# A change to a kernel

A Trainium2 kernel in raw Bass. Each change is traced through the code before it is run; then its result is given, and at the end why.

## The inputs

From the reference program:

~~~python
D_MODEL = 1024
BATCH = 1
SEQ = 512
DEPTH = 2
MEM_LEN = 256
HEAD_DIM = 64
DIFF_HEADS = 4
DIFF_QK = 32
DIFF_V = 2 * DIFF_QK
MLA_HEADS = 4
MLA_Q_RANK = 256
MLA_KV_RANK = 128
MLA_NOPE = 64
MLA_ROPE = 32
MLA_V = 64
SWA_Q_HEADS = 8
SWA_KV_HEADS = 2
SWA_GROUP = SWA_Q_HEADS // SWA_KV_HEADS
SWA_WINDOW = 128
D_MIX = DIFF_HEADS * DIFF_V + MLA_HEADS * MLA_V + SWA_Q_HEADS * HEAD_DIM
IN_SIZES = [DIFF_HEADS * 2 * DIFF_QK, DIFF_HEADS * 2 * DIFF_QK, DIFF_HEADS * DIFF_V,
            MLA_Q_RANK, MLA_KV_RANK, MLA_ROPE,
            SWA_Q_HEADS * HEAD_DIM, SWA_KV_HEADS * HEAD_DIM, SWA_KV_HEADS * HEAD_DIM]
D_IN = sum(IN_SIZES)
IN_SPLITS = [int(v) for v in np.cumsum(IN_SIZES)[:-1]]
X_HEADS = 4
X_HEAD_DIM = D_MODEL // X_HEADS
D_FF = -(-8 * D_MODEL // (3 * 256)) * 256
N_ALIBI = DIFF_HEADS + SWA_Q_HEADS
QBLK = 128
ROPE_THETA = 10000.0
EPS = 1e-6
N_MEM = 256
MIX_HALF = D_MODEL // 2
A_HEADS = 4
A_HEAD_DIM = MIX_HALF // A_HEADS
PAD_MULTIPLE = 2048
def setup_inputs(seed=0):
    out = dict(first_inputs(seed))
    for name, value in second_inputs(seed + 1).items():
        if name != "x":
            out[name + "_2"] = value
    return out
def setup_inputs(seed=0):
    import zlib
    import numpy as np
    out = dict(_drawn_inputs(seed))
    spreads = {}
    factors = {'diff_head_g': 2.928,
     'mla_q_norm_g': 8.0,
     'mla_kv_norm_g': 8.0,
     'g_x_pre': 3.226,
     'g_x_post': 2.923,
     'g_ffn_pre': 2.871,
     'g_ffn_post': 3.966,
     'mem_norm_g_2': 8.0,
     'mix_norm_g_2': 4.55,
     'xattn_norm_g_2': 8.0,
     'mlp_norm_g_2': 4.621,
     'ev_q_norm_g_2': 8.0,
     'ev_k_norm_g_2': 8.0,
     'ev_conv_b_2': 3.495,
     'ev_gate_a_b_2': 8.0,
     'ev_gate_x_b_2': 8.0,
     'od_scale_2': 4.84,
     'xa_q_norm_g_2': 8.0,
     'xa_k_norm_g_2': 8.0}
    for name, (base, spread) in spreads.items():
        noise = np.random.default_rng([zlib.crc32(name.encode()), seed]).standard_normal(out[name].shape)
        drawn = base * np.exp(spread * noise) if base else spread * noise
        out[name] = __import__('jax').numpy.asarray(drawn.astype(out[name].dtype))
    for name, factor in factors.items():
        out[name] = (out[name] * factor).astype(out[name].dtype)
    return out
~~~

## The kernel

This version passes the check below. Parts that the changes do not touch are left out, as marked.

~~~python
# ... lines 1 to 5 stand in the diff
F32 = mybir.dt.float32
F32R = mybir.dt.float32r
I32 = mybir.dt.int32
ACT = mybir.ActivationFunctionType
ALU = mybir.AluOpType
AX_X = mybir.AxisListType.X
P = 128
S = 512
TB = S // P
D = 1024
KD = D // P
DEPTH = 2
MEM = 256
MB = MEM // P
EPS = 1e-6
LOWEST = -3.0e38
MASKED = 1.0e30
DIFF_HEADS, DIFF_QK, DIFF_V = 4, 32, 64
MLA_HEADS, MLA_NOPE, MLA_ROPE, MLA_V = 4, 64, 32, 64
MLA_QK = MLA_NOPE + MLA_ROPE
MLA_Q_RANK, MLA_KV_RANK = 256, 128
SWA_HEADS, SWA_KV, SWA_D, SWA_W = 8, 2, 64, 128
N_ALIBI = DIFF_HEADS + SWA_HEADS
X_HEADS, X_D = 4, 256
D_FF = 2816
D_FF_2 = 4096
MIX = 512
RG_C = 8.0
CONV = 4
POOL_WINDOWS = (2, 4, 8, 16)
SLOPES = [2.0 ** (-8.0 * (i + 1) / N_ALIBI) for i in range(N_ALIBI)]
ROPE_HALF = MLA_ROPE // 2
LATENT = MLA_Q_RANK + MLA_KV_RANK + MLA_ROPE
TILE = 1024
STAGES = 3
SPLITS = 4
AHEAD = SPLITS - 1
C_AQ, C_AK, C_AV, C_CQ, C_CKV, C_KR, C_SQ, C_SK, C_SV = 0, 256, 512, 768, 1024, 1152, 1184, 1696, 1824
def pieces(n, most):
    return [(i, min(most, n - i)) for i in range(0, n, most)]
def chunk_columns(start, count, width=P):
    return [((start + width * m, width),) for m in range(count)]
DIFF_FEATURES = chunk_columns(C_AQ, 2) + chunk_columns(C_AK, 2)
SWA_FEATURES = [((C_SQ + 64 * j, 64), (C_SQ + 64 * (j + 4), 64)) for j in range(4)] + chunk_columns(C_SK, 1)
MIX_VALUES = ((C_AV, 256), (C_SV, 128))
MIX_LATENT = ((C_CQ, LATENT),)
FF_HALVES = pieces(D_FF // P, D_FF // P // 2)
FF2_HALVES = pieces(D_FF_2 // P, D_FF_2 // P // 2)
BANDS = [(max(t - 1, 0), min(t + 1, TB - 1) - max(t - 1, 0) + 1) for t in range(TB)]
def ffn_columns(a, n):
    return [c for m in range(a, a + n) for c in (((P * m, P),), ((D_FF + P * m, P),))]
class Product:
    def __init__(self, key, weights, layer, k, outs, src, data, leave, width=S, k0=0, src0=0, group=4, blocks=0, per=2,
                 **more):
        self.key, self.weights, self.layer, self.k, self.k0 = key, weights, layer, k, k0
        self.src, self.data, self.src0, self.leave, self.width, self.blocks = src, data, src0, leave, width, blocks
        self.norm, self.gain, self.post = more.get("norm"), more.get("gain"), more.get("post")
        self.x_old, self.x_new = more.get("x_old"), more.get("x_new")
        self.half, self.after, self.made = more.get("half", 0), more.get("after"), more.get("made")
        self.tiles = []
        if blocks:
            self.n_out = blocks
            n = sum(w for _, w in outs)
            for c, kn in pieces(k, per):
                self.tiles.append(dict(c=c, kn=kn, cols=tuple(outs), m0=0, g=blocks, n=n, last=c + kn == k, group=0))
        else:
            self.n_out = len(outs)
            for gi, (m0, g) in enumerate(pieces(len(outs), group)):
                cols = tuple(c for o in outs[m0:m0 + g] for c in o)
                rows = TILE // (P * g)
                first = k % rows
                for c, kn in ([(0, first)] if first else []) + [(first + a, b) for a, b in pieces(k - first, rows)]:
                    self.tiles.append(dict(c=c, kn=kn, cols=cols, m0=m0, g=g, n=P * g, last=c + kn == k, group=gi))
        for tile in self.tiles:
            tile["product"] = self
    def bank_freed(self, m):
        if self.leave in ("add_x", "window"):
            return "x_new", (self.x_new, m + (self.half if self.leave == "window" else 0))
        return "left_a" if self.leave in ("wide", "ffn_first", "gate") else "left_v", (self.key, m)
class Attend:
    def __init__(self, key, kind, units, lag, ready, l=0, which=0, pair=1):
        self.key, self.kind, self.units, self.lag, self.ready, self.l, self.which = key, kind, units, lag, ready, l, which
# ... lines 88 to 100 left out
        self.key, self.product, self.dst, self.heads, self.width = key, product, dst, heads, width
        self.gain, self.scale, self.made = gain, scale, made
        self.chunks = [c for h in heads for c in h]
class Schedule:
    def __init__(self):
        self.steps, self.tiles, self.bank, self.before = [], [], {}, {}
# ... lines 107 to 113 left out
    def step(self, *what):
        self.steps.append(what)
# ... lines 116 to 148 left out
    def run_product(self, p, norm=None, beside=None, banks=None, cut=None, after=None):
        n = 0
        if norm:
            first = p.tiles[3]
            cut = {3: [(0, 1), (1, first["g"] - 1)]}
        for n, part in self.product(p, banks, cut, norm):
            if norm and n == 2:
                self.roots(norm)
            if norm and n == 3 and part[0] == 0:
                continue
            if after:
                after(n, part)
            if beside:
                next(beside, None)
# ... lines 163 to 234 left out
        after = self.last_tile()
# ... lines 236 to 250 left out
    def mem_keys(self, key, which, l, data, banks):
        w = ("w_xkv", "xa_w_kv_2")[which]
        p = Product((key, "keys"), w, l, KD, chunk_columns(0, KD), key, data, "mem_k", MEM, group=2, made=which)
        for _ in self.product(p, banks):
            yield
        if which == 1:
            self.head_freed = [None] * 4
            for h in range(0, X_HEADS, 2):
                heads = [[2 * i, 2 * i + 1] for i in (h, h + 1)]
                yield from self.head_norm(HeadNorm((key, "norm", h), (key, "keys"), "kT", heads, MEM, ("xa_k_norm_g_2", 2 * l), 1.0,
                                                   "v_mem"), banks)
    def mem_values(self, key, which, l, half, data, banks):
# ... lines 263 to 265 left out
        for _ in self.product(p, banks):
            yield
    def mem_job(self, key, which, l, gain, dest, halves, banks=(6, 7)):
        yield from self.mem_parts(key, which, gain, dest)
        yield from self.mem_keys(key, which, l, dest, banks)
        for half in range(halves):
            yield from self.mem_values(key, which, l, half, dest, banks)
    def head_norm(self, hn, banks=None):
        for c in hn.chunks:
            slot = self.head_turn % 4
            self.head_turn += 1
            self.head_slot[(hn.key, c)] = (slot, self.head_freed[slot])
            self.head_freed[slot] = ("summed", ("roots", hn.key))
        self.step("head_square", hn)
        yield
        self.take(("roots", hn.key), ("rooted", ("roots", hn.key)), banks)
        self.root_before[hn.key], self.last_root = self.last_root, hn.key
        self.diagonal((hn.key, 0))
        self.step("head_roots", hn)
        yield
        for h, chunks in enumerate(hn.heads):
            if h + 1 < len(hn.heads):
                self.diagonal((hn.key, h + 1))
            self.take(("spread", (hn.key, h)), ("left_v", (hn.key, chunks[-1])), banks)
            self.step("head_spread", hn, h)
    def with_head_norms(self, p, norm, norms):
        followers, due = [], []
        def after(n, part):
            nonlocal due
            for f in due:
                if next(f, "end") == "end":
                    followers.remove(f)
            if part[-1] in norms and p.tiles[n]["last"]:
                f = self.head_norm(norms[part[-1]])
                next(f)
                followers.append(f)
            due = list(followers)
        return after, followers
    def drain(self, followers):
        for f in followers:
            for _ in f:
                pass
def position_tables(s):
    s.step("pos_load")
    yield
    s.step("pos_split")
    yield
    s.step("pos_dist")
    yield
    s.step("pos_near")
    yield
    s.step("pos_angles")
def latents(s, l):
    s.step("lat_norm", l)
    yield
    for c in range(3):
        s.take(("lat", l, c), ("src_lo", (("lat", l), c)), (6, 7))
        s.step("lat_turn", l, c)
        yield
    waiting = []
    def heads(n):
        if n >= 0:
            s.take(("heads", l, n), ("turn_copy", ("heads", l, n)), (6, 7))
            s.step("heads", l, n)
    cut = {0: [(t, 1) for t in range(TB)]}
    q = Product(("q_up", l), "mla_w_q_up", l, 2, ((0, 384),), ("lat", l), "in", "q_up", blocks=TB)
    for n, part in s.product(q, (6, 7), cut):
        heads(part[0] - 1)
        yield
    kv = Product(("kv_up", l), "mla_w_kv_up", l, 1, ((0, 512),), ("lat", l), "in", "kv_up", src0=2, blocks=TB, per=1)
    for n, part in s.product(kv, (6, 7), cut):
        heads(TB + part[0] - 1)
        yield
    heads(2 * TB - 1)
def mem_factors(s, i):
    r = ("mem", i)
    s.run(r, KD, MEM, ("mem_tok", i), ("mem_rows", i), ["dve"] * KD)
    for c in range(KD):
        s.step("mem_square", r, i, c)
        if c % 2:
            yield
    s.roots(r)
    yield
    s.rows(r)
# ... lines 350 to 365 stand in the diff
    units = [dict(t=t, h=h, col=8 * t + 2 * h, turn=t, first=h == 0, finish=h == 3, width=S)
             for t in range(TB) for h in range(DIFF_HEADS)]
    s.attend(Attend(("diff_a", l), "diff", units, 2, ("left_v", (vals.key, TB - 1)), l), 5)
# ... lines 369 to 375 stand in the diff
    s.attend(Attend(("swa_a", l), "swa", units, 2, ("left_v", (swa.key, len(SWA_FEATURES) - 1)), l, pair=2), 14)
    s.fill_all()
    s.phase()
    steps = 17
    s.background.append(s.mem_job(("mem", 0, l, 0), 0, l, ("g_x_mem", KD * l), "halves", 1))
    units = [dict(t=t, h=h, col=4 * t + h, turn=t, first=h == 0, finish=h == 3, width=S)
             for t in range(TB) for h in range(MLA_HEADS)]
    mla = Attend(("mla_a", l), "mla", units, 2, ("turn_copy", ("heads", l, 2 * TB - 1)), l)
    s.attend(mla, steps)
    s.fill_all()
    turn = ("mix_o", l)
    s.turn_tokens(turn, range(KD), ("left_v", (mla.key, "finish", len(units) - 1)))
    s.phase()
    post, key = ("post", 1, l, "mix"), ("mem", 0, l, 1)
    s.run(post, KD, S, "rstd_tok", "rstd", ["dve"] * KD)
    out = Product(("w_out", l), "w_out", l, KD, chunk_columns(0, KD), turn, "in", "wide", gain=("g_mix_post", KD * l), post=post)
    s.run_product(out, None, s.mem_parts(key, 0, ("g_x_mem", KD * l), "mem"))
    s.background.append(s.mem_values(key, 0, l, 1, "mem", (6, 7)))
    s.fill(2)
    new, n = ("x", 1, l, "mix"), ("pre", 1, l, "x")
    s.post_norm(post, n, ("g_x_pre", KD * l), x, new, s.last_tile())
    return n, new
def add_to_x(s, p, n):
    for tile, part in s.product(p, cut={7: [(m, 1) for m in range(4)]}):
        i = s.last_tile()
        for c in {4: (0, 1), 5: (2, 3)}.get(tile, ()):
            s.step("chunk", n, c, i)
        if tile == 7:
            for c in {4: (4,), 5: (5,), 7: (6, 7)}.get(part[0], ()):
                s.step("chunk", n, c, i - 1 if c < 6 else i)
def cross(s, which, l, norm, x, next_gain, post_gain=None):
    w_q, w_o = (("w_xq", "w_xo"), ("xa_w_q_2", "xa_w_o_2"))[which]
    s.phase()
    q = Product(("xq", which, l), w_q, l, KD, chunk_columns(0, KD), norm, "in", "xq", norm=norm, made=which)
    ready = ("left_v", (q.key, KD - 1))
    if which == 0:
        s.run_product(q, norm)
    else:
        s.head_freed = [None] * 4
        norms = {m: HeadNorm((q.key, m), q.key, "qT", [[m - 3, m - 2], [m - 1, m]], S, ("xa_q_norm_g_2", 2 * l), X_D ** -0.5, "head_sq")
                 for m in (3, 7)}
        after, followers = s.with_head_norms(q, norm, norms)
        s.run_product(q, norm, after=after)
        s.drain(followers)
        ready = ("left_v", (norms[7].key, KD - 1))
    units = [dict(t=t, h=h, col=X_HEADS * t + h, turn=X_HEADS * t + h, first=True, finish=True, width=MEM)
             for t in range(TB) for h in range(X_HEADS)]
    a = Attend(("cross_a", which, l), "cross", units, 2, ready, l, which)
    s.attend(a)
    turn = ("cross_o", which, l)
    s.turn_tokens(turn, range(KD), ("left_v", (a.key, "finish", len(units) - 1)))
    new, n = ("x", 1 + which, l, "cross"), ("pre", 1 + which, l, "ffn")
    if which == 0:
        post = ("post", 1, l, "cross")
        s.run(post, KD, S, "rstd_tok", "rstd", ["dve"] * KD)
        out = Product(("xo", which, l), w_o, l, KD, chunk_columns(0, KD), turn, "in", "wide", gain=(post_gain, KD * l), post=post)
        s.run_product(out)
        s.post_norm(post, n, (next_gain, KD * l), x, new, s.last_tile())
    else:
        s.pre_norm(n, (next_gain, KD * l), new)
        add_to_x(s, Product(("xo", which, l), w_o, l, KD, chunk_columns(0, KD), turn, "in", "add_x", x_old=x, x_new=new), n)
    return n, new
def ffn(s, l, norm, x, next_n, next_gain):
    s.phase()
    post = ("post", 1, l, "ffn")
    for half, (a0, n) in enumerate(FF_HALVES):
        made = ("h", 1, l, half)
        p = Product(("ffn_in", l, half), "w_ffn_in", l, KD, ffn_columns(a0, n), norm, "in", "gate_up", norm=norm, made=made,
                    after=s.last_tile() if half else None)
        s.run_product(p, None if half else norm)
        if half:
            s.run(post, KD, S, "rstd_tok", "rstd", ["pool"] * (KD - 3) + ["dve"] * 3)
        p = Product(("ffn_out", l, half), "w_ffn_out", l, n, chunk_columns(0, KD), made, "h", "ffn_out" if half else "ffn_first",
                    k0=a0, gain=("g_ffn_post", KD * l), post=post)
        beside = iter(())
        if l == 0 and half == 0:
            s.step("mem_whole", 1)
            beside = mem_factors(s, 1)
        s.run_product(p, None, beside)
    new = ("x", 1, l, "ffn")
    s.post_norm(post, next_n, next_gain, x, new, s.last_tile())
    return next_n, new
def relu_mlp(s, l, norm, x, next_n):
    s.phase()
    for half, (a0, n) in enumerate(FF2_HALVES):
# ... lines 461 to 463 left out
        s.run_product(p, None if half else norm)
# ... lines 465 to 467 left out
        after = s.last_tile()
# ... lines 469 to 477 left out
        else:
            s.run_product(p)
    return next_n, x
def pool_mixer(s, l, norm, x):
    s.phase()
    key = ("mem", 1, l)
    memory = iter(s.mem_job(key, 1, l, ("mem_norm_g_2", 0), "mem", 0, None))
# ... lines 485 to 506 left out
    after = s.last_tile()
    sums(0)
    for c in range(KD):
# ... lines 510 to 518 left out
        if c >= 5:
            for _ in memory:
                pass
# ... lines 522 to 525 left out
    for _ in s.mem_values(key, 1, l, 1, "mem", None):
        pass
# ... lines 528 to 536 left out
def attention_and_lru(s, l, norm, x):
# ... lines 538 to 541 left out
    s.run_product(rg, norm)
    s.step("gate_src")
    for which, name in enumerate(("ev_gate_a_w_2", "ev_gate_x_w_2")):
# ... lines 545 to 558 left out
    after, followers = s.with_head_norms(qk, None, norms)
    s.run_product(qk, None, lru, after=after)
    s.drain(followers)
    v = Product(("v2", l), "ev_w_in_2", 0, KD, ((2 * MIX, MIX),), norm, "in", "v2", blocks=TB, norm=norm)
    s.run_product(v, None, lru)
    for _ in lru:
        pass
# ... lines 566 to 619 left out
        self.squared, self.rooted, self.small_a = (at[n] for n in self.NAMES[10:13])
        self.w_lo, self.src_lo, self.left_v, self.soft, self.x_new = (at[n] for n in self.NAMES[13:18])
        self.added_v, self.small_v, self.added_p, self.made_p = (at[n] for n in self.NAMES[18:22])
# ... lines 623 to 631 left out
        self.name, self.engine, self.counting, self.notes = name, engine, counting, notes
# ... lines 633 to 672 left out
    return t[:, 0:4, :].rearrange("p a (b c) -> p (a b) c", b=2)
class Tensors:
    def __init__(self, nc, ctx, dram, outT):
        self.dram, self.outT = dram, outT
        self.g_at, self.r_at, self.c_at = dram["gain_at"], dram["row_at"], dram["constant_at"]
        count = [0]
        def sb(space, name, shape, dt=F32):
            count[0] += 1
            return space.enter_context(nc.sbuf_tensor(f"{name}_{count[0]}", shape, dt))
        self.bank = [ctx.enter_context(nc.psum_tensor(f"bank{i}", [P, 512], F32)) for i in range(8)]
        self.xT = sb(ctx, "xT", [P, KD, S])
        self.in_hi = sb(ctx, "in_hi", [P, KD, S], F32R)
        self.in_lo = sb(ctx, "in_lo", [P, KD, S], F32R)
        self.wide = sb(ctx, "wide", [P, KD, S])
        self.stage = sb(ctx, "stage", [P, STAGES, TILE])
        self.w_hi = sb(ctx, "w_hi", [P, SPLITS, TILE], F32R)
        self.w_lo = sb(ctx, "w_lo", [P, SPLITS, TILE], F32R)
        self.squares = sb(ctx, "squares", [P, 2, S])
        self.sq_sum = sb(ctx, "sq_sum", [P, S])
        self.diagonal = sb(ctx, "diagonal", [P, 2, TB, P])
        self.head_roots = sb(ctx, "head_roots", [P, 4 * TB])
        self.mem_stage = sb(ctx, "mem_stage", [P, 2, MEM])
        self.kT = sb(ctx, "kT", [P, KD, MEM])
        self.v_mem = sb(ctx, "v_mem", [P, MB, D])
        self.rstd = sb(ctx, "rstd", [P, S])
        self.log_decay = sb(ctx, "log_decay", [P, 4, 4])
        self.sqrt_table = sb(ctx, "sqrt_table", [P, 1])
        self.rstd_tok = sb(ctx, "rstd_tok", [P, TB])
        self.root_tok = sb(ctx, "root_tok", [P, 4 * TB])
        self.mem_rstd = [sb(ctx, f"mem_rstd{i}", [P, MEM]) for i in range(2)]
        self.mem_rstd_tok = [sb(ctx, f"mem_rstd_tok{i}", [P, MB]) for i in range(2)]
        self.ident = sb(ctx, "ident", [P, P])
        self.ones = sb(ctx, "ones", [P, P])
        self.eps = sb(ctx, "eps", [P, 1])
        self.gains = sb(ctx, "gains", [P, dram["gains"].shape[1]])
        self.constants = sb(ctx, "constants", [P, dram["constants"].shape[1]])
        self.o_tok = in_rows(self.wide, TB)
        self.lat = self.v_mem[:, :, :].rearrange("p a b -> p (a b)")[:, 0:TB * LATENT].rearrange("p (t f) -> p t f", t=TB)
        self.head_tok = self.kT[:, :, :].rearrange("p a b -> p (a b)")[:, 0:2 * 384].rearrange("p (s f) -> p s f", s=2)
        self.gate, self.up = in_rows(self.kT, 4)[:, 0:2, :], in_rows(self.v_mem, 4)[:, 0:2, :]
        self.relu = self.gate
        self.mem_now = sb(ctx, "mem_now", [P, KD, MEM])
        self.exps, self.turned = {}, {}
        def attention(space, kind, depth, width):
            self.exps[kind] = sb(space, "exps", [P, depth, width])
            self.turned[kind] = sb(space, "turned", [P, 2, width])
        with ExitStack() as block1:
            self.dist = sb(block1, "dist", [P, TB, S])
            self.near = sb(block1, "near", [P, TB, 3 * P])
            self.cosines = sb(block1, "cosines", [P, TB, ROPE_HALF])
            self.sines = sb(block1, "sines", [P, TB, ROPE_HALF])
            self.rows = sb(block1, "rows", [P, dram["rows"].shape[1]])
            with ExitStack() as mix:
                self.qk = sb(mix, "qk", [P, 9, S])
                self.vals = sb(mix, "vals", [P, TB, 384])
                with ExitStack() as tables:
                    self.pos_row = sb(tables, "pos_row", [P, S], I32)
                    self.pos_hi = sb(tables, "pos_hi", [P, S], I32)
                    self.pos_lo = sb(tables, "pos_lo", [P, S], I32)
                    self.pos_tok = sb(tables, "pos_tok", [P, TB], I32)
                    self.tok_hi = sb(tables, "tok_hi", [P, TB], I32)
                    self.tok_lo = sb(tables, "tok_lo", [P, TB], I32)
                    self.posf = sb(tables, "posf", [P, TB])
                    self.tok_hif = sb(tables, "tok_hif", [P, TB])
                    self.tok_lof = sb(tables, "tok_lof", [P, TB])
                    self.t0 = sb(tables, "t0", [P, S])
                    self.t1 = sb(tables, "t1", [P, S])
                    self.ang = sb(tables, "ang", [P, TB, ROPE_HALF])
                    self.angle_turns = sb(tables, "angle_turns", [P, TB, ROPE_HALF])
                self.stats = sb(mix, "stats", [P, 5, 64])
                self.lam_all = sb(mix, "lam_all", [P, 8])
                self.lam_tmp = sb(mix, "lam_tmp", [P, 2, DIFF_QK])
                self.sink_e = sb(mix, "sink_e", [P, SWA_HEADS])
                self.hstat = sb(mix, "hstat", [P, 3, DIFF_HEADS])
                with ExitStack() as space:
                    attention(space, "diff", 6, S)
                with ExitStack() as heads:
                    self.q_mla = sb(heads, "q_mla", [P, MLA_HEADS, S])
                    self.v_mla = sb(heads, "v_mla", [P, TB, MLA_HEADS * MLA_V])
                    self.stats2 = sb(heads, "stats2", [P, 3, TB * MLA_HEADS])
# ... lines 753 to 758 stand in the diff
                        attention(space, "swa", 3, 3 * P)
                    with ExitStack() as space:
                        attention(space, "mla", 3, S)
                self.mem_hi1 = sb(mix, "mem_hi", [P, KD, MEM], F32R)
                self.mem_lo1 = sb(mix, "mem_lo", [P, KD, MEM], F32R)
        with ExitStack() as first:
            first.enter_context(nc.sbuf_tensor("block1_kept", [P, TB * S + TB * 3 * P + 2 * TB * ROPE_HALF
                                                               + dram["rows"].shape[1]], F32))
            with ExitStack() as space:
                self.qT = sb(space, "qT", [P, KD, S])
                self.x_stats = sb(space, "stats", [P, 2, TB * X_HEADS])
                self.x_inv = sb(space, "inv", [P, TB * X_HEADS])
                self.head_sq = sb(space, "head_sq", [P, 4, S])
                attention(space, "cross", 3, MEM)
            with ExitStack() as space:
                most = max(n for _, n in FF_HALVES)
                sb(space, "aside", [P, 352])
                self.h_hi1 = sb(space, "h_hi", [P, most, S], F32R)
                self.h_lo1 = sb(space, "h_lo", [P, most, S], F32R)
        with ExitStack() as space:
            most = max(n for _, n in FF2_HALVES)
            sb(space, "aside", [P, 368])
            self.h_hi2 = sb(space, "h_hi", [P, most, S], F32R)
            self.h_lo2 = sb(space, "h_lo", [P, most, S], F32R)
        with ExitStack() as space:
            self.mem_hi2 = sb(space, "mem_hi", [P, KD, MEM], F32R)
            self.mem_lo2 = sb(space, "mem_lo", [P, KD, MEM], F32R)
            self.h2 = sb(space, "h2", [P, 2, S])
            self.sums2 = sb(space, "sums2", [P, 2, 2, S])
        with ExitStack() as mix:
            self.qk2 = sb(mix, "qk", [P, 8, S])
            self.v2 = sb(mix, "v", [P, TB, MIX])
            self.rg = sb(mix, "rg", [P, 8, S])
            with ExitStack() as gates:
                self.xc_hi = sb(gates, "xc_hi", [P, 4, S], F32R)
                self.xc_lo = sb(gates, "xc_lo", [P, 4, S], F32R)
            self.log_count = sb(mix, "log_count", [P, TB, S])
            with ExitStack() as lru:
                self.tmp = sb(lru, "tmp", [P, 4, S])
            self.stats3 = sb(mix, "stats", [P, 4, TB * 4])
            attention(mix, "dil", 4, S)
    def gain(self, at, c=0, n=1):
        a = self.g_at[at[0]] + at[1] + c
        return self.gains[:, a:a + n]
    def constant(self, name, a=0, n=None):
        at, width = self.c_at[name]
        return self.constants[:, at + a:at + a + (width if n is None else n)]
    def row(self, name, a=0, n=None):
        at, width = self.r_at[name]
        return self.rows[:, at + a:at + a + (width if n is None else n)]
    def weights(self, tile):
        r, n = tile["i"] % SPLITS, tile["kn"] * tile["n"]
        return (w[:, r, 0:n].rearrange("p (k c) -> p k c", k=tile["kn"]) for w in (self.w_hi, self.w_lo))
    def source(self, data, l=0):
        if data == "in":
            return self.in_hi[:, :, :], self.in_lo[:, :, :]
        if data == "halves":
            return halves_of(self.in_hi), halves_of(self.in_lo)
        if data == "xc":
            return self.xc_hi[:, :, :], self.xc_lo[:, :, :]
        if data == "mem":
            return (self.mem_hi1[:, :, :], self.mem_lo1[:, :, :]) if l == 0 else (self.mem_hi2[:, :, :], self.mem_lo2[:, :, :])
        return (self.h_hi1[:, :, :], self.h_lo1[:, :, :]) if l == 1 else (self.h_hi2[:, :, :], self.h_lo2[:, :, :])
    def squares_of_heads(self, made):
        return in_rows(self.v_mem, 4) if made == "v_mem" else self.head_sq[:, :, :]
    def to_norm(self, dst):
        return {"kT": self.kT, "qT": self.qT, "qk2": self.qk2}[dst]
    def factors(self, run):
        if run["tok"] == "rstd_tok":
            return self.rstd_tok[:, :], self.rstd[:, :]
        i = run["tok"][1]
        return self.mem_rstd_tok[i][:, :], self.mem_rstd[i][:, :]
def run_steps(schedule, handlers):
    for kind, *what in schedule.steps:
        if kind in handlers:
            handlers[kind](*what)
def tensor_program(pe, schedule, sig, t):
    tiles = schedule.tiles
    done = {}
    def bank_free(what):
# ... lines 839 to 918 left out
    def lat_turn(l, c):
        bank = bank_free(("lat", l, c))
        pe.wait_ge(sig.small_v, ("lat", l))
        for b in range(TB):
            mm = pe.engine.transpose(bank[:, b * P:(b + 1) * P], t.lat[:, b, c * P:(c + 1) * P], t.ident[:, :])
        mm.then_inc(pe.up(sig.turned, ("lat", l, c)), 1)
# ... lines 925 to 988 left out
def scalar_program(act, schedule, sig, t):
# ... lines 990 to 1003 left out
        act.engine.activation(t.w_hi[:, i % SPLITS, 0:n], t.stage[:, s, 0:n], ACT.Copy).then_inc(act.up(sig.w_hi, i), 1)
    def load_sqrt():
        act.settle()
        act.wait_ge(sig.made_p, "constants")
        act.engine.activation(t.sqrt_table[:, :], t.eps[:, :], ACT.Sqrt).then_inc(act.up(sig.small_a), 1)
    def square(r, c, src):
        run = schedule.runs[r]
        act.wait_before("vector", "scalar")
        if c == 0:
            if run["previous"]:
                act.wait_ge(sig.summed, ("roots", run["previous"]))
            out = t.sq_sum[:, 0:run["width"]]
        else:
            slot, freed = schedule.square_slot[(r, c)]
            if freed:
                act.wait_ge(*sig.event(freed))
            out = t.squares[:, slot, 0:run["width"]]
        act.engine.activation(out, src, ACT.Square).then_inc(act.up(sig.squared, (r, c)), 1)
    def x_ready(x, c):
        if x == "x0":
            act.wait_ge(sig.x_in[c // 2], "x")
        else:
            act.wait_ge(sig.x_new, (x, c))
    def chunk(n, c, after):
        run = schedule.runs[n]
        x_ready(run["x"], c)
        if run["gain"]:
            if after is not None:
                act.wait_ge(sig.mm, ("tile", after))
            act.engine.activation(t.in_hi[:, c, :], t.xT[:, c, :], ACT.Copy,
                                  scale=t.gain(run["gain"], c)).then_inc(act.up(sig.src_hi, (n, c)), 1)
        square(n, c, t.xT[:, c, :])
    def leave(p, m):
        bank = t.bank[schedule.bank[("out", p.key, m)]]
        if p.leave == "wide":
            if m == 0:
                load_sqrt()
            act.wait_ge(sig.mm, ("out", p.key, m))
            square(p.post, m, bank[:, :])
            act.engine.activation(t.wide[:, m, :], bank[:, :], ACT.Copy,
                                  scale=t.gain(p.gain, m)).then_inc(act.up(sig.left_a, (p.key, m), ("wide", p.post, m)), 1)
        elif p.leave == "ffn_first":
            act.wait_ge(sig.mm, ("out", p.key, m))
            act.wait_before(*everyone)
            act.engine.activation(t.wide[:, m, :], bank[:, :], ACT.Copy).then_inc(act.up(sig.left_a, (p.key, m), ("first", p.post, m)), 1)
        elif p.leave == "ffn_out":
            if m == 0:
                load_sqrt()
            act.wait_ge(sig.left_v, (p.key, m))
            square(p.post, m, t.wide[:, m, :])
            if m % 4 == 3:
                for c in range(m - 3, m + 1):
                    act.engine.activation(t.wide[:, c, :], t.wide[:, c, :], ACT.Copy,
                                          scale=t.gain(p.gain, c)).then_inc(act.up(sig.left_a, ("wide", p.post, c)), 1)
        elif p.leave == "gate_up":
            i, b = m // 2, (m // 2) % 2
            if m % 2 == 0:
                act.wait_ge(sig.left_v, (p.key, m))
                act.engine.activation(t.gate[:, b, :], t.gate[:, b, :], ACT.Silu).then_inc(act.up(sig.left_a, (p.key, "silu", i)), 1)
                return
            h_hi, _ = t.source("h", 1)
            act.wait_ge(sig.left_v, (p.key, "h", i))
            act.wait_before(*everyone)
            if p.after is not None:
                act.wait_ge(sig.mm, ("tile", p.after))
            act.engine.activation(h_hi[:, i, :], t.up[:, b, :], ACT.Copy).then_inc(act.up(sig.src_hi, (p.made, i)), 1)
        elif p.leave == "relu":
            h_hi, _ = t.source("h", 2)
            act.wait_ge(sig.left_v, (p.key, m))
            act.engine.activation(t.relu[:, m % 2, :], t.relu[:, m % 2, :], ACT.Square).then_inc(act.up(sig.left_a, (p.key, "sq", m)), 1)
            act.settle()
            act.wait_before(*everyone)
            if p.after is not None:
                act.wait_ge(sig.mm, ("tile", p.after))
            act.engine.activation(h_hi[:, m, :], t.relu[:, m % 2, :], ACT.Copy).then_inc(act.up(sig.src_hi, (p.made, m)), 1)
        elif p.leave == "add_x":
            if m == 0:
                load_sqrt()
        elif p.leave == "lat":
            act.wait_ge(sig.left_v, (p.key, m))
# ... lines 1084 to 1090 stand in the diff
            split(tile["i"] + AHEAD)
    def leave_part(tile, part):
        for m in part:
            leave(tile["product"], m)
    def gate(tile, which):
        p = tile["product"]
        split(tile["i"] + AHEAD)
        out, bias = ((t.wide, "ev_gate_a_b_2"), (t.rg, "ev_gate_x_b_2"))[which]
        for c in range(4):
            act.wait_ge(sig.mm, ("out", p.key, c))
            act.wait_before(*everyone)
            act.wait_ge(sig.small_v, ("conv", c))
            act.engine.activation(out[:, c, :], t.bank[schedule.bank[("out", p.key, c)]][:, :], ACT.Sigmoid,
                                  bias=t.gain((bias, c)), scale=1.0).then_inc(act.up(sig.left_a, (p.key, c)), 1)
    def gate_src():
        for c in range(4):
            act.wait_ge(sig.small_v, ("conv", c))
            act.wait_before(*everyone)
            act.engine.activation(t.xc_hi[:, c, :], t.wide[:, 4 + c, :], ACT.Copy).then_inc(act.up(sig.src_hi, ("xc", c)), 1)
    def root(key, n, count):
        before = schedule.root_before[key]
        act.wait_ge(sig.summed, ("roots", key))
        if before:
            act.wait_ge(sig.small_v, ("recip", before))
        act.wait_ge(sig.made_p, "constants")
        bank = t.bank[schedule.bank[("roots", key)]]
        act.engine.activation(t.root_tok[:, 0:n], bank[:, 0:n], ACT.Sqrt, scale=1.0 / count,
                              bias=t.eps[:, 0:1]).then_inc(act.up(sig.rooted, ("roots", key)), 1)
    def roots(r):
        root(r, schedule.runs[r]["width"] // P, D)
    def rows(r):
        run = schedule.runs[r]
        act.wait_ge(sig.summed, ("spread", r))
        act.engine.activation(t.factors(run)[1], t.bank[schedule.bank[("spread", r)]][:, 0:run["width"]],
                              ACT.Copy).then_inc(act.up(sig.rooted, ("rows", r)), 1)
    def head_square(hn):
        sq = t.squares_of_heads(hn.made)
        dst = t.to_norm(hn.dst)
        for c in hn.chunks:
            slot, freed = schedule.head_slot[(hn.key, c)]
            act.wait_before(*everyone)
            if freed:
                act.wait_ge(*sig.event(freed))
            act.wait_ge(sig.left_v, (hn.product, c))
            act.engine.activation(sq[:, slot, 0:hn.width], dst[:, c, :], ACT.Square).then_inc(act.up(sig.squared, (hn.key, c)), 1)
    def head_roots(hn):
        root(hn.key, len(hn.heads) * hn.width // P, P * len(hn.heads[0]))
    def turn(key, c, after, ready):
        act.wait_ge(sig.turned, (key, c))
        act.wait_ge(sig.mm, ("tile", after))
        act.engine.activation(t.in_hi[:, c, :], t.bank[schedule.bank[("turn", key, c)]][:, :],
                              ACT.Copy).then_inc(act.up(sig.src_hi, (key, c)), 1)
    def plain(key, c, after):
        act.wait_ge(sig.small_v, ("y", c - 4))
        act.wait_ge(sig.mm, ("tile", after))
        act.engine.activation(t.in_hi[:, c, :], t.rg[:, c, :], ACT.Copy).then_inc(act.up(sig.src_hi, (key, c)), 1)
    def mem_part(key, which, gain, c, dest):
        hi, _ = t.source(dest, which)
        act.wait_ge(sig.mem_in[schedule.mem_chunks[(key, c)] % 2], (key, c))
        act.wait_before(*everyone)
        act.engine.activation(hi[:, c, :], t.mem_stage[:, schedule.mem_chunks[(key, c)] % 2, :], ACT.Copy,
                              scale=t.gain(gain, c)).then_inc(act.up(sig.src_hi, (key, c)), 1)
    def mem_square(r, i, c):
        act.wait_ge(sig.whole_in[i], i)
        square(r, c, t.mem_now[:, c, :])
    def lat_norm(l):
        for j, n in enumerate((MLA_Q_RANK, MLA_KV_RANK)):
            act.settle()
            act.engine.activation(t.lat_root[:, :, j], t.lat_sq[:, :, j], ACT.Sqrt, scale=1.0 / n,
                                  bias=t.eps[:, 0:1]).then_inc(act.up(sig.small_a, ("lat_root", l, j)), 1)
    def lat_turn(l, c):
        gain = ("mla_q_norm_g", 2 * l + c) if c < 2 else ("mla_kv_norm_g", l)
        act.wait_ge(sig.turned, ("lat", l, c))
        act.wait_before(*everyone)
        act.engine.activation(t.in_hi[:, c, :], t.bank[schedule.bank[("lat", l, c)]][:, :], ACT.Copy,
                              scale=t.gain(gain)).then_inc(act.up(sig.src_hi, (("lat", l), c)), 1)
    def heads(l, n):
        dst, scale = (t.q_mla, MLA_QK ** -0.5) if n < TB else (t.qk, 1.0)
        b = n % TB
        act.wait_ge(sig.turned, ("heads", l, n))
# ... lines 1171 to 1266 left out
def vector_program(dve, schedule, sig, t):
# ... lines 1268 to 1279 left out
    def add_squares(r, c):
# ... lines 1281 to 1287 left out
        dve.engine.tensor_tensor(total, total, t.squares[:, schedule.square_slot[(r, c)][0], 0:run["width"]],
# ... lines 1289 to 1361 left out
    def leave(p, m):
# ... lines 1363 to 1379 left out
        elif p.leave in ("vals", "lat", "v2"):
            out, n = {"vals": (t.vals, 384), "lat": (t.lat, LATENT), "v2": (t.v2, MIX)}[p.leave]
# ... lines 1382 to 1440 left out
    def gate_up(p, m, bank):
# ... lines 1442 to 1453 left out
        _, h_lo = t.source("h", 1)
        h_hi, _ = t.source("h", 1)
# ... lines 1456 to 1504 left out
    def kv_up(p, b, bank):
# ... lines 1506 to 1513 left out
        rotate(k[:, 0:1, MLA_NOPE:], t.lat[:, b:b + 1, MLA_Q_RANK + MLA_KV_RANK:LATENT], b, 1, (p.key, "rope", b), (p.key, "rotated", b))
# ... lines 1515 to 1554 left out
    def lat_norm(l):
# ... lines 1556 to 1559 left out
        for b in range(TB):
            for j, (a, n) in enumerate(((0, MLA_Q_RANK), (MLA_Q_RANK, MLA_KV_RANK))):
                dve.engine.tensor_scalar(t.lat[:, b, a:a + n], t.lat[:, b, a:a + n], t.lat_f[:, b, j:j + 1], None,
                                         ALU.mult).then_inc(dve.up(sig.small_v, ("lat", l)), 1)
    def lat_turn(l, c):
        gain = ("mla_q_norm_g", 2 * l + c) if c < 2 else ("mla_kv_norm_g", l)
        dve.wait_ge(sig.src_hi, (("lat", l), c))
        dve.engine.scalar_tensor_tensor(t.in_lo[:, c, :], t.bank[schedule.bank[("lat", l, c)]][:, :], t.gain(gain),
                                        t.in_hi[:, c, :].bitcast(F32), ALU.mult,
                                        ALU.subtract).then_inc(dve.up(sig.src_lo, (("lat", l), c)), 1)
# ... lines 1570 to 1667 left out
    def finish_diff(a, k, bank, b):
        c0 = 8 * b
        dst = t.o_tok[:, b, 0:256].rearrange("p (h d) -> p h d", h=DIFF_HEADS)
        hsq = t.squares[:, 0, 0:DIFF_HEADS * DIFF_V]
# ... lines 1672 to 1821 left out
def gpsimd_program(pool, schedule, sig, t):
# ... lines 1823 to 1826 left out
    def add_squares(r, c):
# ... lines 1828 to 1834 left out
        pool.engine.tensor_tensor(total, total, t.squares[:, schedule.square_slot[(r, c)][0], 0:run["width"]],
# ... lines 1836 to 1862 left out
def sync_program(sp, schedule, sig, t):
# ... lines 1864 to 1899 left out
    def mem_whole(i):
# ... lines 1901 to 1909 left out
    run_steps(schedule, dict(setup=setup, split=split, product=product, gate=gate, pos_load=pos_load, mem_begin=mem_begin,
                             mem_part=mem_part, mem_whole=mem_whole, finish=finish, phase=sp.phase))
# ... lines 1912 to 1956 left out
def lay_out(inputs):
# ... lines 1958 to 1966 left out
    for name, _ in GAINS:
# ... lines 1968 to 1984 left out
    constants = np.concatenate([a for _, a in cols], axis=1)
# ... lines 1986 to 2000 left out
def kernel(**inputs):
    import concourse.bacc as bacc
    from concourse.bass_utils import run_bass_kernel_spmd
# ... lines 2004 to 2010 left out
~~~

## The check

Each version is built for the chip and then run in the instruction-level simulator with its race detector on. The run must end, and the outputs must be finite and agree with the reference within bounds. A version can fail by a data race, a semaphore race, a deadlock, NaN or inf, wrong values, a read of memory that it has not written, or a refusal by the build. The simulator fills memory that was never written with NaN and refuses most reads of bytes that still belong to an earlier tile.

## Change 1, to the kernel above

~~~diff
--- before.py
+++ after.py
@@ -1,5 +1,4 @@
 from contextlib import ExitStack
-from itertools import chain
 import numpy as np
 import concourse.bass as bass
 from concourse import mybir
@@ -350,16 +349,16 @@
     yield
 def mix(s, l, norm, x):
     s.phase()
-    beside = chain(position_tables(s), mem_factors(s, 0)) if l == 0 else iter(())
+    beside = position_tables(s) if l == 0 else iter(())
     diff = Product(("diff", l), "w_in", l, KD, DIFF_FEATURES, norm, "in", "mix_qk", norm=norm)
-    if l == 0:
-        s.step("mem_whole", 0)
     s.run_product(diff, norm, beside)
     vals = Product(("vals", l), "w_in", l, KD, MIX_VALUES, norm, "in", "vals", blocks=TB, norm=norm)
     s.run_product(vals, None, beside)
     for _ in beside:
         pass
     s.phase()
+    if l == 0:
+        s.step("mem_whole", 0)
     s.step("lam", l)
     swa = Product(("swa", l), "w_in", l, KD, SWA_FEATURES, norm, "in", "mix_qk", group=2, norm=norm, half=len(DIFF_FEATURES))
     s.background.append(s.product(swa, (6, 7)))
@@ -369,7 +368,10 @@
     s.fill_all()
     s.phase()
     lat = Product(("lat", l), "w_in", l, KD, MIX_LATENT, norm, "in", "lat", blocks=TB, norm=norm)
-    s.run_product(lat)
+    beside = mem_factors(s, 0) if l == 0 else iter(())
+    s.run_product(lat, None, beside)
+    for _ in beside:
+        pass
     s.background.append(latents(s, l))
     units = [dict(t=t, h=h, col=8 * t + h, turn=t, first=h == 0, finish=h == 7, width=BANDS[t][1] * P)
              for t in range(TB) for j in range(SWA_HEADS // 2) for h in (j, j + 4)]
@@ -753,6 +755,7 @@
                     self.rope_a = sb(heads, "rope_a", [P, MLA_HEADS, ROPE_HALF])
                     self.rope_b = sb(heads, "rope_b", [P, MLA_HEADS, ROPE_HALF])
                     self.lat_sq = sb(heads, "lat_sq", [P, TB, 2])
+                    self.lat_squared = sb(heads, "lat_squared", [P, MLA_Q_RANK])
                     self.lat_root = sb(heads, "lat_root", [P, TB, 2])
                     self.lat_f = sb(heads, "lat_f", [P, TB, 2])
                     with ExitStack() as space:
@@ -1084,7 +1087,7 @@
             act.wait_before(*everyone)
             for j, (a, n) in enumerate(((0, MLA_Q_RANK), (MLA_Q_RANK, MLA_KV_RANK))):
                 act.settle()
-                act.engine.activation(t.squares[:, 1, 0:n], t.lat[:, m, a:a + n], ACT.Square,
+                act.engine.activation(t.lat_squared[:, 0:n], t.lat[:, m, a:a + n], ACT.Square,
                                       accum_out=t.lat_sq[:, m, j:j + 1]).then_inc(act.up(sig.small_a, (p.key, m)), 1)
     def product(tile, part):
         if part[0] == tile["m0"]:
~~~

### Trace

1. Hunks in order.
 - The `chain` import goes.
 - In `mix`, `beside` for l=0 keeps only `position_tables`. `mem_whole` 0 (DMA to `mem_now`, `whole_in[0]`) moves after the second `s.phase()`.
 - `mem_factors(s, 0)` (`squares`, `sq_sum`, two banks, `root_tok`, `mem_rstd[0]`) now runs beside the `lat` product and is drained after it.
 - New tensor `lat_squared` [128, 256] fp32 in the `heads` space.
 - The `lat` leave on ScalarE writes its squares there instead of to `t.squares[:, 1, 0:n]`.

2. Name check. The only printed use of `chain` was the replaced line. `iter(())` and exhausted generators are safe for `next(beside, None)`.

3. Who needs the moved results? `mem_rstd[0]` and `mem_rstd_tok[0]` serve memory keys and values of layer 0. The first such job is the `s.background.append(s.mem_job(("mem", 0, l, 0)...` line, after the swa attention and another phase. The drain loop completes the factors before that.

4. `mem_whole` 0 before its reader. It is traced in the diff attention phase, and `mem_square` does `act.wait_ge(sig.whole_in[i], i)`. `mem_now` is its own tensor; its next writer is `mem_whole` 1 in the ffn, several phases later. The sync body of `mem_whole` is left out; its step still precedes all eight reads.

5. Hand run of the interleaving. `lat` has k=8, per=2, hence 4 tiles: c=0, 2, 4, 6. Each calls `next(beside, None)` once. Call 1 registers the run and emits squares c=0, 1; call 2 c=2, 3; call 3 c=4, 5; call 4 c=6, 7. The drain emits roots, then rows. All eight squares thus lie beside the product, and the ScalarE leaves for m=0..3 fall near its end.

6. Does `squares` collide? Square c=0 goes to `sq_sum`, the others to slots of `squares` freed by `freed` events. The old leave wrote slot 1 with no such event and would have met a VectorE `add_squares` read. The new line writes `t.lat_squared[:, 0:n]`, so that meeting is absent.

7. Another writer of `squares` now lies in between: `finish_diff` uses `hsq = t.squares[:, 0, 0:...]` in the diff phase. The `freed` event for slot 0 knows only the pre-norm run. However, `square` opens with `act.wait_before("vector", "scalar")`, and `s.phase()` stands between diff attention and `lat`. A VectorE toucher of `hsq` is covered. The rest of `finish_diff` is left out.

8. `sq_sum`: at c=0 `act.wait_ge(sig.summed, ("roots", run["previous"]))`. Run registration order remains pre-norm, mem 0, mix post, so this names the matmul that last read `sq_sum`. `root_tok` is guarded by `("recip", before)`.

9. Banks. `lat` holds four accumulating banks while `mem_factors` takes one for roots and one for spread, both after the last product tile. The bodies of `take` and `roots` are left out. The old order ran the same takes around `vals`, also `blocks=TB`. Here the lat banks have their leave steps around the same point, so each requested release has an earlier producer.

10. Bytes of `lat_squared`. Floats before it in `heads`: q_mla 2048, v_mla 1024, stats2 48, rope 128, lat_sq 8 = 3256. It occupies 3256..3512. The diff attention's `exps` covers 0..3072 and `turned` 3072..4096, so it overlays `turned`. Could ScalarE write while TensorE still reads it? The leave has `act.wait_before(*everyone)` ahead of the first write, in a later phase. Width 256 holds both n=256 and n=128. Consecutive writes of it are separated by `act.settle()`, which matters because queue order alone does not show the earlier write complete. It is never read as data.

11. Shifted tensors. `lat_root` and `lat_f` land at 3512..3528, still over `turned`, as before (3256..3272). Swa exps start at 3528 instead of 3272, also over it. No new partner tensor appears below them.

12. Space. Block 1's mla peak is 3712 + R + 6556 + 5832 + 256 = 16356 + R floats, R being the `rows` width. The second-block MLP peak is 368 + 16384 = 16752. The global tensors add 38202 floats plus gains and constants. With R near 400 the two peaks are about equal; R, gains and constants are not printed, so the total cannot be formed. Growth is 1 KiB at most.

13. Deadlock? Every engine walks the same step list. Squares wait on a DMA one phase older, adds on squares, roots on adds; nothing waits on a later step.

14. Weighing. No fault follows from the printed lines. The riskiest new access is the memory squares into `squares` after `finish_diff`, closed by `act.wait_before("vector", "scalar")`; next is `lat_squared` over `turned`, closed by `act.wait_before(*everyone)`. The forecast is a pass, with small residual doubt about space and the hidden bank code.

Verdict before the run: it passes the check (chance of passing: 84 in 100).

### Result

The version passed the check.

## Why change 1 passed

A near version failed with a data race:

~~~text
RaceCondition: Single-core race (core 0)
READ(squares_8) without proper synchronization with prior op WRITE(squares_8) which is Activation instruction #106, but this READ is only synchronized with Activation instructions through #103.
Prior Instruction I-15440 : ACT Activation wait:S[small_a]>=9 out=[dt.float32@squares_8_set+512:[[1024, 128], [1, 256]], dt.float32@lat_sq_62_set+2:[[8, 128], [1, 1]]] in=[dt.float32@v_mem_14_set+416:[[2048, 128], [1, 256]], 0, 1, 0] func=ActivationFunctionType.Square  update:S[small_a]++1
[cut]
~~~

From that version to this one:

~~~diff
--- before.py
+++ after.py
@@ -756,4 +756,5 @@
                     self.rope_b = sb(heads, "rope_b", [P, MLA_HEADS, ROPE_HALF])
                     self.lat_sq = sb(heads, "lat_sq", [P, TB, 2])
+                    self.lat_squared = sb(heads, "lat_squared", [P, MLA_Q_RANK])
                     self.lat_root = sb(heads, "lat_root", [P, TB, 2])
                     self.lat_f = sb(heads, "lat_f", [P, TB, 2])
@@ -1087,5 +1088,5 @@
             for j, (a, n) in enumerate(((0, MLA_Q_RANK), (MLA_Q_RANK, MLA_KV_RANK))):
                 act.settle()
-                act.engine.activation(t.squares[:, 1, 0:n], t.lat[:, m, a:a + n], ACT.Square,
+                act.engine.activation(t.lat_squared[:, 0:n], t.lat[:, m, a:a + n], ACT.Square,
                                       accum_out=t.lat_sq[:, m, j:j + 1]).then_inc(act.up(sig.small_a, (p.key, m)), 1)
     def product(tile, part):
~~~

The easy place to break was the `lat` leave on ScalarE. The move puts the eight `mem_square` steps beside the `lat` product, so the two slots of `t.squares` are in use by memory squares and the adds that read them. The near version's leave still wrote `t.squares[:, 1, 0:n]`, with no `freed` event for slot 1.

Its message names that write: output `squares_8_set+512`, which is slot 1, accumulator at `lat_sq_62_set+2` and input at `v_mem_14_set+416`, hence m=1, j=0. The read was ordered only through Activation #103, while the write is #106. The reader is not named; likely it is `add_squares` reading `t.squares[:, schedule.square_slot[(r, c)][0], ...]`.

The rule comes from the code and the message: a slot handed round by `square_slot` may be written only once its earlier readers and writers are known complete, through its `freed` event or other waits that cover them. Here the leave writes `t.lat_squared[:, 0:n]`, which nothing reads. The new bytes lie over diff attention's `turned`; `act.wait_before(*everyone)` comes first, after a phase change. Before the change, `mem_factors` was drained before the diff attention, so no memory square was live at the `lat` leave.

The trace in hindsight. The forecast was right. Step 6 decided it: the old leave "wrote slot 1 with no such event and would have met a VectorE `add_squares` read". The near run confirms the unordered slot 1 write; the engine of the reader stays likely. One label is wrong: step 3 gives `mem_rstd[0]` to the memory keys and values "of layer 0", but `mem_factors(s, 0)` runs once, at l=0, while `mem_job(..., 0, l, ...)` with `made=which` is called for both layers, so the index is `which` and the factors serve the first block's two layers; the first job named there is still the right one. Recounted: 3256 and 3512 floats for `lat_squared`, 16356 + R, 16752 and 38202 all hold. Step 7 on the `freed` event of slot 0, step 9 on banks and the placement of leaves in step 5 rested on left-out bodies of `take`, `product` and the schedule. The pass settles for the simulator and build the doubts about space, the bank order and the overlay on `turned`; no chip run is shown.

To carry over. When a job that uses rotating scratch slots is moved beside another product, list every direct writer of that scratch in the new neighbourhood and check that each waits on the slot's release or has its own buffer.
